# A change to a kernel

A Trainium2 kernel in raw Bass. Each change is traced through the code before it is run; then its result is given, and at the end why.

## The inputs

From the reference program:

~~~python
D_MODEL = 1024
BATCH = 1
SEQ = 256
DEPTH = 2
GRID_W = 64
CTX_LEN = 256
N_MOD = 9
SC_WIDTH = 512
SC_KSIZE = 3
ML_HEADS = 4
ML_DQK = 128
ML_DV = 256
ML_CHUNK = 64
ML_QK_W = ML_HEADS * ML_DQK
ML_V_W = ML_HEADS * ML_DV
DA_HEADS = 4
DA_HALF = 64
DA_DV = 2 * DA_HALF
DA_QK_W = DA_HEADS * 2 * DA_HALF
DA_V_W = DA_HEADS * DA_DV
Q_BLOCK = 128
ROPE_BASE = 10000.0
FFN_HIDDEN = 2816
ALPHA = (2 * DEPTH) ** 0.25
BETA = (8 * DEPTH) ** -0.25
LN_EPS = 1e-5
kernel_name = 'hybrid_conv_mlstm_diffattn_prefix_block'
_drawn_inputs = setup_inputs
def setup_inputs(seed: int = 0) -> dict:
    key = jax.random.key(seed)
    ks = iter(jax.random.split(key, 32))
    def nrm(shape, s):
        return jax.random.normal(next(ks), shape, jnp.float32) * s
    n_in = sum(mixer_split_sizes())
    f_off = 3 * SC_WIDTH + 2 * ML_QK_W + 2 * ML_V_W + 2 * ML_HEADS
    forget_bias = jnp.tile(jnp.linspace(3.0, 6.0, ML_HEADS, dtype=jnp.float32), 2)
    return {
        'x': nrm((BATCH, SEQ, D_MODEL), 1.0),
        'c': nrm((BATCH, D_MODEL), 1.0),
        'ctx': nrm((BATCH, CTX_LEN, D_MODEL), 1.0),
        'c_ctx': nrm((D_MODEL,), 1.0),
        'w_ada': nrm((DEPTH, D_MODEL, N_MOD * D_MODEL), 0.5 * D_MODEL ** -0.5),
        'b_ada': nrm((DEPTH, N_MOD * D_MODEL), 0.02),
        'ln_g': 1.0 + nrm((DEPTH, 3, D_MODEL), 0.02),
        'ln_b': nrm((DEPTH, 3, D_MODEL), 0.02),
        'ffn1_up': nrm((DEPTH, D_MODEL, 2 * FFN_HIDDEN), D_MODEL ** -0.5),
        'ffn1_down': nrm((DEPTH, FFN_HIDDEN, D_MODEL), BETA * FFN_HIDDEN ** -0.5),
        'ffn2_up': nrm((DEPTH, D_MODEL, 2 * FFN_HIDDEN), D_MODEL ** -0.5),
        'ffn2_down': nrm((DEPTH, FFN_HIDDEN, D_MODEL), BETA * FFN_HIDDEN ** -0.5),
        'w_in': nrm((DEPTH, D_MODEL, n_in), D_MODEL ** -0.5),
        'b_in': nrm((DEPTH, n_in), 0.02).at[:, f_off:f_off + 2 * ML_HEADS].add(forget_bias),
        'conv_w': nrm((DEPTH, SC_KSIZE, SC_WIDTH), SC_KSIZE ** -0.5),
        'w_sc': nrm((DEPTH, SC_WIDTH, D_MODEL), BETA * SC_WIDTH ** -0.5),
        'w_ml': nrm((DEPTH, ML_V_W, D_MODEL), BETA * ML_V_W ** -0.5),
        'w_da': nrm((DEPTH, DA_V_W, D_MODEL), BETA * DA_V_W ** -0.5),
        'w_o': nrm((DEPTH, D_MODEL, D_MODEL), BETA * D_MODEL ** -0.5),
        'lam_q1': nrm((DEPTH, DA_HALF), 0.1),
        'lam_k1': nrm((DEPTH, DA_HALF), 0.1),
        'lam_q2': nrm((DEPTH, DA_HALF), 0.1),
        'lam_k2': nrm((DEPTH, DA_HALF), 0.1),
        'da_norm_g': 1.0 + nrm((DEPTH, DA_DV), 0.02),
    }
def setup_inputs(seed=0):
    import zlib
    import numpy as np
    out = dict(_drawn_inputs(seed))
    spreads = {}
    factors = {'lam_q1': 3.371, 'lam_k1': 8.0, 'lam_q2': 8.0, 'lam_k2': 8.0, 'da_norm_g': 45.346}
    for name, (base, spread) in spreads.items():
        noise = np.random.default_rng([zlib.crc32(name.encode()), seed]).standard_normal(out[name].shape)
        drawn = base * np.exp(spread * noise) if base else spread * noise
        out[name] = jnp.asarray(drawn.astype(out[name].dtype))
    for name, factor in factors.items():
        out[name] = (out[name] * factor).astype(out[name].dtype)
    return out
~~~

## The kernel

This version passes the check below. Parts that the changes do not touch are left out, as marked.

~~~python
import math
import numpy as np
import concourse.bass as bass
from concourse import mybir
F32 = mybir.dt.float32
F32R = mybir.dt.float32r
ACT = mybir.ActivationFunctionType
ALU = mybir.AluOpType
AXX = mybir.AxisListType.X
P = 128
D = 1024
KD = D // P
SEG = 256
TOK = 2 * SEG
TT = TOK // P
DEPTH = 2
# ... lines 17 to 21 left out
HEADS = 4
DQK = 128
DA_HALF = 64
ALPHA = (2 * DEPTH) ** 0.25
# ... lines 26 to 36 left out
SEC = {"sb": 0, "cg": 4, "sx": 8, "mq": 12, "mk": 16, "mv": 20, "mo": 28,
       "dq": 36, "dk": 40, "dv": 44, "gs": 48, "gm": 56, "gd": 64}
# ... lines 39 to 44 left out
assert ADA_OF[1, "up0"] + ADA_UP == ADA_OF[1, "down0"] == DEPTH * ADA_BLOCKS - ADA_DOWN[1]
NORMS = 3 * DEPTH
# ... lines 47 to 51 left out
CTX, LAT = (0, slice(0, SEG)), (1, slice(SEG, TOK))
# ... lines 53 to 67 left out
def centre_index(n, k):
    return CENTRED_WO.index(k) if is_wo(n) else k
def before(n, count, first=1):
    return sum(count(m) for m in range(first, n))
# ... lines 72 to 83 left out
def u_count(n, order, k):
    return items_before(n, 0) + len(ITEM) * order + ITEM_OF[k] + 1
# ... lines 86 to 88 left out
    return tile * P + (16 if tile >= 36 else 0)
def bias_at(layer, tile):
    if layer == 0:
# ... lines 92 to 121 stand in the diff
    for h in range(HEADS):
        if layer == DEPTH - 1:
            s3 = order.index(("ml_s", h, 3))
            order[s3], order[s3 + 1] = order[s3 + 1], order[s3]
        elif vector:
            n0 = order.index(("ml_n", h, 0))
            order[n0 - 1:n0 + 2] = order[n0:n0 + 2] + order[n0 - 1:n0]
    return order
ORDERS = [proj_order(layer) for layer in range(DEPTH)]
ROPES = [step[1] for step in ORDERS[0] if step[0] == "rope"]
EVAC_ENGINE = {"mq": "act", "mk": "dve", "mv": "act", "cg": "act", "sx": "dve", "sb": "dve",
               "mo": "act", "dv": "act", "dq": "act", "dk": "act"}
X_ONLY = {"cg", "sx", "sb", "mq", "mo", "dq"}
def proj_plan(order):
    plan, r, n, a, d = {}, 0, 0, 0, 0
    for step in order:
        if step[0] in EVAC_ENGINE:
# ... lines 139 to 141 left out
            a += EVAC_ENGINE[step[0]] == "act"
            d += EVAC_ENGINE[step[0]] == "dve"
    assert n == CH_PROJ
    return plan, r, a, d
def attention_units(layer):
    tiles = range(2 if layer == DEPTH - 1 else 0, TT)
    return [(head, t, range(2 if t < 2 else 4)) for t in tiles for head in range(HEADS)], 16 * layer
# ... lines 149 to 151 left out
    order = []
# ... lines 153 to 170 left out
GATE_ORDERS = [gate_order(layer) for layer in range(DEPTH)]
GATE_KN = {"gs": KD, "gm": KD, "gd": KD, "sc": 4, "ml": 8, "da": 4}
GATE_CHUNKS = [[step for step in order if step[0] in GATE_KN] for order in GATE_ORDERS]
assert [len(a) for a in GATE_CHUNKS] == [6 * KD] * DEPTH
def gate_nth(step):
# ... lines 176 to 184 stand in the diff
def bases():
    out, r, a, d = {}, 0, 4, 4
    for layer in range(DEPTH):
        for name in ("up0", "down0", "proj", "gate", "wo", "up1", "down1"):
            out[layer, name] = (r, a, d)
            kind = name.rstrip("01")
            r += {"up": CH_UP, "down": CH_DOWN, "proj": PROJ_R[layer], "gate": 6 * KD, "wo": CH_WO}[kind]
            a += {"up": KF, "down": 0, "proj": PROJ_A[layer], "gate": 3 * KD, "wo": 0}[kind]
            d += {"up": KF, "down": branches(3 * layer + (1 if name == "down0" else 3)), "proj": PROJ_D[layer],
                  "gate": 3 * KD, "wo": branches(3 * layer + 2)}[kind]
    return out, r
BASES, CHUNKS = bases()
def last_chunks(n):
    return BASES[(n - 1) // 3, "down0" if n % 3 == 1 else "down1"][0] + 4 * KD - 4
APART = {last_chunks(n) + q: (n, q) for n in range(1, NORMS) if not is_wo(n) for q in range(4)}
LATE = BASES[DEPTH - 1, "gate"][0]
assert LATE % RAW == 0
def raw_place(base, c, i=0, step=0):
# ... lines 203 to 206 left out
    before = LATE // RAW if slot < RAW else 0
    return (slot, 16 * (before + (r - LATE) // RAW_LATE + 1) + 16 * step // RAW_LATE * i,
            r - RAW_LATE + 1 + step * i)
def segments(s, n, t0):
    if n == 0:
        found = [(max(s * P, t0), TOK)]
    elif s >= 2:
        found = [(SEG, (s + 1) * P)]
    else:
        found = [(0, (s + 1) * P), (SEG, TOK)] if t0 == 0 else [(SEG, TOK)]
# ... lines 217 to 221 left out
def build(nc, x, c, ctx, c_ctx, w_ada, b_ada, ln_g, ln_b, ffn1_up, ffn1_down, ffn2_up, ffn2_down,
# ... lines 223 to 225 left out
    def at(name, shape, dtype, offset=None):
        size = int(np.prod(shape[1:])) * 4
        if offset is None:
            offset = spot[0]
            spot[0] += (size + 31) // 32 * 32
        return nc.alloc_sbuf_tensor_at(name, shape, dtype, offset=offset)
# ... lines 232 to 242 left out
    mods = at("mods", [P, DEPTH * MODT, 2], F32)
# ... lines 244 to 253 left out
    neg_lam = at("neg_lam", [P, DEPTH], F32)
    lam_e = at("lam_e", [P, DEPTH, 2], F32)
    gate_bias = at("gate_bias", [P, DEPTH], F32)
# ... lines 257 to 260 left out
    region = spot[0] = (spot[0] + P - 1) // P * P
    spot[0] += 96 * 1024
    scr = [at(f"scr{i}", [P, TOK], F32) for i in range(6)]
    assert spot[0] <= 229368, spot[0]
    KB = 1024
    ada_acc = [scr[4][:, :], ada_acc1[:, :]]
    ada_in_up = at("ada_in_up", [P, 2, 2 * BLOCK], F32, region + 88 * KB)
    ada_in_down = at("ada_in_down", [P, 2, 2 * BLOCK], F32, region + 96 * KB)
    g_hi = at("g_hi", [P, KF, TOK], F32R, region)
    g_lo = at("g_lo", [P, KF, TOK], F32R, region + KF * TOK * 4)
    x_in = at("x_in", [P, TT, D], F32, region)
    rows = at("rows", [P, 4, P], F32, region + 16 * KB)
    stage = at("stage", [P, 16, D], F32, region + 24 * KB)
    lam_in = at("lam_in", [P, DEPTH, 4, DA_HALF], F32, region + 20 * KB)
    lam_p = at("lam_p", [P, DEPTH, 2, DA_HALF], F32, region + 22 * KB)
    y_out = at("y_out", [P, 2, D], F32, region)
    ysc_hi = at("ysc_hi", [P, 4, TOK], F32R, region)
    ysc_lo = at("ysc_lo", [P, 4, TOK], F32R, region + 8 * KB)
    yml_hi = at("yml_hi", [P, 8, TOK], F32R, region + 16 * KB)
    yml_lo = at("yml_lo", [P, 8, TOK], F32R, region + 32 * KB)
    vaug = at("vaug", [P, TT, HEADS, 257], F32, region + 16 * KB)
    neg_g = at("neg_g", [P, TOK], F32, region + 33 * KB)
    am = at("am", [P, TT, P], F32, region + 35 * KB)
    em = at("em", [P, TT, 64], F32, region + 37 * KB)
    xt = at("xt", [P, 2, TOK], F32, region + 38 * KB)
    hs = at("hs", [P, 2, SEG], F32, region + 42 * KB)
    hf = at("hf", [P, SEG], F32, region + 44 * KB)
    pw = at("pw", [P, 2, TT, TOK], F32, region + 48 * KB)
    nam = at("nam", [P, TT, 64], F32, region + 45 * KB)
    cgt, cv = scr[0], scr[1]
    zpad = at("zpad", [P, 2, SEG + 2], F32, region + 96 * KB + 4 * 2 * KB)
    dav = at("dav", [P, TT, HEADS, P], F32, region + 48 * KB)
    yda_hi = at("yda_hi", [P, 4, TOK], F32R, region)
    yda_lo = at("yda_lo", [P, 4, TOK], F32R, region + 8 * KB)
    yda_whole = at("yda_whole", [P, 4, TOK], F32, region + 80 * KB)
    gt = [at(f"gt{i}", [P, TOK], F32, region + (64 + 2 * i) * KB) for i in range(8)]
    ht = at("ht", [P, 8, TOK], F32, region + 64 * KB)
    oda = at("oda", [P, TT, HEADS, P], F32, region + 64 * KB)
    ssq = at("ssq", [P, TT, HEADS], F32, region + 72 * KB)
    prob = scr[0:2]
    wgt = prob[0]
    wgt_t = at("wgt_t", [P, TOK], F32, region + 75 * KB)
    junk = at("junk", [P, P], F32, region + 77 * KB)
    z_sofar = [at(f"zp{i}", [P, TOK], F32, region + (56 + 2 * i) * KB) for i in range(4)]
    z_sofar += [at("zp4", [P, TOK], F32, region + 73 * KB), at("zp5", [P, TOK], F32, region + 77 * KB + KB // 2),
                scr[5], ada_acc1]
    gated = [scr[2], scr[3], scr[4], scr[0], scr[1]]
    z_hi = at("z_hi", [P, KD, TOK], F32R, region + 64 * KB)
    z_lo = at("z_lo", [P, KD, TOK], F32R, region + 80 * KB)
    qt = at("qt", [P, HEADS, TOK], F32, region + 80 * KB)
    kt = at("kt", [P, HEADS, TOK], F32, region + 88 * KB)
    dqk = at("dqk", [P, 8, TOK], F32, region + 80 * KB)
    wg_hi = at("wg_hi", [P, KD, P], F32R, region + 56 * KB)
    wg_lo = at("wg_lo", [P, KD, P], F32R, region + 60 * KB)
    apart_hi = at("apart_hi", [P, 6, P], F32R, region + 88 * KB)
    apart_lo = at("apart_lo", [P, 6, P], F32R, region + 92 * KB)
    def value_bank(v):
        return (6 if v < 8 else 4) + v % 2
    def y_number(layer, kind, i):
        return 12 * layer + i + (4 if kind == "mo" else 0)
# ... lines 321 to 369 left out
    x_turned, hi_done, lo_done, chunk_used, evac_act, evac_dve = (
        sem(n) for n in ("x_turned", "hi_done", "lo_done", "chunk_used", "evac_act", "evac_dve"))
# ... lines 372 to 379 left out
    cols_mod, u_hi_done, u_ready, h_ready = (sem(n) for n in ("cols_mod", "u_hi_done", "u_ready", "h_ready"))
    yf_ready, y_hi_done, y_ready = (sem(n) for n in ("yf_ready", "y_hi_done", "y_ready"))
    v_turned, v_placed, rot_done, rope_done = (sem(n) for n in ("v_turned", "v_placed", "rot_done", "rope_done"))
# ... lines 383 to 403 left out
    def t0_of(layer, x_only=True):
# ... lines 405 to 410 left out
        layer, i = (n - 1) // 3, (n - 1) % 3
# ... lines 412 to 420 left out
        layer, i = (n - 1) // 3, (n - 1) % 3
# ... lines 422 to 456 left out
        step = GATE_CHUNKS[layer][n - 4]
# ... lines 458 to 463 left out
    for layer in range(DEPTH):
# ... lines 465 to 472 left out
    def _(sp):
# ... lines 474 to 495 left out
        def up(layer, f):
# ... lines 497 to 512 left out
            if f == 0:
                wait(sp, chunk_used, BASES[layer, "up0"][0])
# ... lines 515 to 561 left out
        for layer in range(DEPTH):
# ... lines 563 to 574 left out
    def _(pe):
# ... lines 576 to 657 left out
        def interleaved(base, n):
            orders = seg_order(n)[0:1] if n == 4 else seg_order(n)
            items = [(order, seg, k) for order, (_, seg) in enumerate(orders) for k in range(KD)]
            for step in range(len(items) + LAG[3]):
                for q in range(4):
# ... lines 663 to 670 left out
                    if q == 0:
                        pe.wait_ge(u_ready, u_count(n, order, k))
# ... lines 673 to 683 left out
        def up(layer, f, n):
            base, a0, d0 = BASES[layer, f"up{f}"]
# ... lines 686 to 691 left out
            def body(i):
                for q in range(4):
                    pe.wait_ge(evac_act if q % 2 == 0 else evac_dve, (a0 if q % 2 == 0 else d0) - 1 + 2 * i + q // 2)
                    chunk(base + q + 4 * i, (base + q) % SPLIT, q, of(u_hi, u_lo, range(KD), t), t)
                    if q == 0 and block is not None and not (isinstance(i, int) and i < 2):
# ... lines 697 to 701 left out
        def down(layer, f):
            base, a0, d0 = BASES[layer, f"down{f}"]
# ... lines 704 to 708 left out
            def part(q, i, cols_of, signal=chunk_used, bank=None, after_k=None, then=None):
                r = base + q + 8 * i
                ks = (LAST_K if is_apart(r) else DOWN_K)[q % 4]
                chunk(r, (base + q) % SPLIT, q // 4 if bank is None else bank, of(g_hi, g_lo, ks, cols_of), cols_of,
                      first=(q % 4 == 0), last=(q % 4 == 3), signal=signal, after_k=after_k, then=then)
            def body(i):
                for q in range(8):
# ... lines 716 to 720 left out
                    if q == 6 and block is not None and isinstance(i, int) and i < ADA_DOWN[layer]:
# ... lines 722 to 728 left out
            if len(segs) == 2:
# ... lines 730 to 735 left out
                if block is not None:
# ... lines 737 to 751 left out
        def proj(layer, step):
            r, n, _, _ = PLANS[layer][step]
            base, a0, d0 = BASES[layer, "proj"]
            t = slice(t0_of(layer, step[0] in X_ONLY), TOK)
            if n >= 4:
                earlier = [m for m in range(n) if PROJ_BANK[m] == PROJ_BANK[n]]
                pe.wait_ge(*proj_done(layer, earlier[-1]))
                if n > BESIDE_ML[-1]:
                    pe.wait_ge(hsum_ready, nth_out(layer, HEADS - 1, TT - 1) + 1)
# ... lines 761 to 766 stand in the diff
            g = 12 * layer + v
            wait(pe, v_placed, g - 1)
            if v == 0:
                pe.wait_ge(gate_act, 5 * layer + 1)
            if v == 8:
                pe.wait_ge(ht_ready, HEADS * (layer + 1))
            for t in range(TT):
                m = pe.transpose(ps[value_bank(v)][:, t * P:(t + 1) * P], scr[4 + v % 2][:, t * P:(t + 1) * P], ident)
            m.then_inc(v_turned, 1)
        def rope(layer, i):
            kind = ("dq", i) if i < 4 else ("dk", i - 4)
            pe.wait_ge(evac_act, BASES[layer, "proj"][1] + PLANS[layer][kind][2] + 1)
            g = 8 * layer + ROPES.index(i)
            wait(pe, rope_done, g - 1)
            pe.matmul(ps[6 + g % 2][:, 0:SEG], rot_w, dqk[:, i, SEG:TOK], start=True, stop=True
                      ).then_inc(rot_done, 1)
        def gates(layer):
            pe.wait_ge(wg_ready, layer + 1)
            for k in range(KD):
                pe.wait_ge(u_ready, u_count(3 * layer + 1, 1, k))
# ... lines 787 to 790 left out
        def gates_turn(layer):
            pe.wait_ge(gate_dve, layer + 1)
            pe.wait_ge(v_placed, 12 * layer + 8)
            for t in range(TT):
                m = pe.transpose(ps[7][:, t * P:(t + 1) * P], gt[0][:, t * P:(t + 1) * P], ident)
            m.then_inc(gate_turn, 1)
        def ml_scores(layer, head, s):
            t0 = t0_of(layer)
            u = HEADS * layer + head
            if s == 0:
# ... lines 801 to 803 left out
                for n in range(2):
                    own, row = slice(64 * n, 64 * n + 64), 64 * n + head
                    m = pe.matmul(ps[4 + n][:, t0:TOK], ident[own, row:row + 1].to_broadcast([64, P]),
                                  neg_g[own, t0:TOK], start=True, stop=True)
                m.then_inc(ng_ready, 1)
                base, a0, d0 = BASES[layer, "proj"]
                pe.wait_ge(evac_act, a0 + PLANS[layer]["mq", head][2] + 1)
                pe.wait_ge(evac_dve, d0 + PLANS[layer]["mk", head][3] + 1)
                wait(pe, hsum_ready, nth_out(layer, head, 0))
            ts = max(t0, SEG if s >= 2 else 0)
            pe.matmul(ps[SCORE_ML[s]][:, ts:TOK], kt[:, head, s * P:(s + 1) * P], qt[:, head, ts:TOK],
                      start=True, stop=True).then_inc(s_ready, 1)
        def turn_h(layer, head, t):
# ... lines 817 to 820 left out
            for e in range(2):
                m = pe.transpose(ps[4 + e][:, t * P:(t + 1) * P], hs[:, t % 2, e * P:(e + 1) * P], ident)
            m.then_inc(h_turned, 1)
        def ml_numerator(layer, head, t):
# ... lines 825 to 827 left out
            u = HEADS * layer + head
# ... lines 829 to 837 left out
        def scores(layer, v):
# ... lines 839 to 841 left out
            if v < HEADS:
# ... lines 843 to 867 left out
        def attention_outputs(layer):
# ... lines 869 to 871 left out
            for head in range(HEADS):
                pe.wait_ge(o_scaled, HEADS * layer + head + 1)
# ... lines 874 to 938 left out
        for layer in range(DEPTH):
# ... lines 940 to 952 left out
    def _(act):
# ... lines 954 to 964 left out
        def ahead(base, c, i=0, step=0, kn=KD):
            r = base + c + SPLIT
            if isinstance(i, int) and r + step * i >= CHUNKS:
                return
            split(r + step * i, r % SPLIT, raw_place(base, c + SPLIT, i, step), kn)
# ... lines 970 to 974 left out
        for n, a in enumerate((lam_q1, lam_k1, lam_q2, lam_k2)):
            act.dma_start(lam_in[:, :, n, :], a.rearrange("l d -> (l d)").partition_broadcast(P)
                          .rearrange("p (l d) -> p l d", l=DEPTH)).then_inc(lam_landed, 16)
        act.wait_ge(zeroed, 2)
        for layer in range(DEPTH):
# ... lines 980 to 992 left out
        def modulate(n, order, ks):
            s, seg = seg_order(n)[order]
            for k in ks:
                if k == 0 and order == 0:
                    act.wait_ge(cols_mod, n + 1)
                item, done = ITEM_OF[k], u_count(n, order, 0) - 1
                if n:
                    act.wait_ge(ln_xn, xn_count(n, order, k))
                if item >= 3:
                    act.wait_ge(u_ready, done + item - 1)
                elif order:
                    act.wait_ge(u_ready, done - 1 if item < 2 else done)
                act.activation(u32_of(k), h[:, k, seg], ACT.Identity, scale=mod_a[:, k, s:s + 1],
                               bias=mod_b[:, k, s:s + 1])
                m = act.activation(u_hi[:, k, seg], h[:, k, seg], ACT.Identity, scale=mod_a[:, k, s:s + 1],
                                   bias=mod_b[:, k, s:s + 1])
                if k == ITEM[item][-1]:
                    m.then_inc(u_hi_done, 1)
# ... lines 1011 to 1015 left out
        def squares(n, ks, order=0):
# ... lines 1017 to 1042 left out
        def up(layer, f):
            base, a0, d0 = BASES[layer, f"up{f}"]
# ... lines 1045 to 1047 left out
            def body(i):
                for q in range(4):
# ... lines 1050 to 1058 left out
                    if q == 2 and block is not None and not (isinstance(i, int) and i < 2):
# ... lines 1060 to 1074 left out
        def down(layer, f):
            base = BASES[layer, f"down{f}"][0]
            block = ADA_OF.get((layer, f"down{f}"))
            n = 3 * layer + 2 * f + 1
            def body(i):
                for q in range(8):
                    ahead(base, q, i, 8, down_kn(q))
                    if q == 6 and block is not None and isinstance(i, int) and i < ADA_DOWN[layer]:
# ... lines 1083 to 1098 left out
            if two:
                deviation(n, 0)
                ahead(base, 4, i, 8)
                modulate(n, 0, (0,))
                ahead(base, 5, i, 8)
                modulate(n, 0, (1,))
                ahead(base, 6, i, 8)
                squares(n, (6,), 1)
                modulate(n, 0, (2, 3))
                ahead(base, 7, i, 8)
                modulate(n, 0, (4, 5))
                squares(n, (7,), 1)
# ... lines 1111 to 1117 stand in the diff
                deviation(n, 0)
                for k in range(KD):
                    act.wait_ge(ln_xn, xn_count(n, 0, k))
# ... lines 1121 to 1123 left out
            act.activation(hi[:, k, t0:TOK], src[:, t0:TOK], ACT.Copy).then_inc(y_hi_done, 1)
        def proj(layer, step):
            kind, i = step
# ... lines 1127 to 1133 stand in the diff
            if kind == "sb":
                split_y(y, scr[2 + y % 2], ysc_hi, i, t0)
                return
            act.wait_ge(chunk_used, base + r + 1)
            ct, cc = bias_at(layer, SEC[kind] + i)
            bias = cols[:, ct, cc:cc + 1]
            if kind == "cg":
                dst, func = cgt[:, t0:TOK], ACT.Identity
                if i:
                    act.wait_ge(evac_dve, d0 + PLANS[layer]["sx", i - 1][3] + 1)
            elif kind == "mq":
                dst, func = qt[:, i, t0:TOK], ACT.Identity
            elif kind in ("mv", "dv"):
                v = i if kind == "mv" else 8 + i
                wait(act, v_turned, 12 * layer + v - 1)
                if v in (8, 9):
                    act.wait_ge(yf_ready, y_number(layer, "sb", 3) + 1)
                dst, func = scr[4 + v % 2][:, t0:TOK], ACT.Identity
            elif kind == "mo":
                dst, func = scr[i % 2][:, t0:TOK], ACT.Tanh
                act.wait_ge(yf_ready, y - 1 if i >= 2 else y_number(layer, "sb", 3) + 1)
            else:
                act.wait_ge(s_ready, TT * (HEADS * layer + i + 1))
                dst, func = dqk[:, i if kind == "dq" else 4 + i, t0:TOK], ACT.Identity
            act.activation(dst, ps[PROJ_BANK[n]][:, t0:TOK], func, bias=bias, scale=0.5 if kind == "mo" else 1.0
                           ).then_inc(evac_act, 1)
        def gates(layer, part):
            if part == 0:
                act.wait_ge(mg_done, layer + 1)
                act.wait_ge(gate_in, 16 * 4 * DEPTH)
# ... lines 1164 to 1169 left out
        def ml_gates(layer):
            act.wait_ge(gate_turn, layer + 1)
            turned = ps[7][:, :].rearrange("p (t n) -> p t n", t=TT)
            act.activation(am[:, :, :], turned, ACT.Copy).then_inc(gate_act, 1)
            act.activation(nam[:, :, :], turned[:, :, 0:64], ACT.Copy, scale=-1.0).then_inc(gate_act, 1)
            act.activation(em[:, :, :], turned[:, :, 64:128], ACT.Exp, scale=-1.0).then_inc(gate_act, 1)
        def ml_scores(layer, head, s):
            t0 = t0_of(layer)
            u = HEADS * layer + head
# ... lines 1179 to 1182 left out
            for n in range(2):
# ... lines 1184 to 1187 left out
                for b, e in found:
                    cuts = [(b, e)]
                    if diag is not None and b <= diag * P < e:
                        own = slice(diag * P, (diag + 1) * P)
                        link(act.activation(xt[:, n, own], ps[4 + n][:, own], ACT.Relu, scale=-1.0,
                                            bias=nam[:, s, row:row + 1]))
                        m = act.activation(xt[:, n, own], xt[:, n, own], ACT.Exp, scale=-1.0)
                        cuts = [(b, diag * P), ((diag + 1) * P, e)]
                    for cb, ce in cuts:
                        if cb < ce:
                            m = act.activation(xt[:, n, cb:ce], ps[4 + n][:, cb:ce], ACT.Exp,
                                               bias=am[:, s, row:row + 1])
                m.then_inc(e_ready, 1)
        def ml_turned(layer, head):
            t0 = t0_of(layer)
            act.wait_ge(h_turned, nth_out(layer, head, TT - 1) + 1)
# ... lines 1204 to 1230 left out
        def head_deviations(layer):
# ... lines 1232 to 1234 left out
            act.activation(ssq[:, first:TT, :], ssq[:, first:TT, :], ACT.Sqrt, scale=1.0 / P, bias=small[:, 0:1]
                           ).then_inc(o_std, 1)
        def attention_high(layer):
            t0 = t0_of(layer)
            base = BASES[layer, "gate"][0]
            act.wait_ge(chunk_used, base + GATE_CHUNKS[layer].index(("sc", KD - 1)) + 1)
            for head in range(HEADS):
                act.wait_ge(yda_f, 4 * layer + head + 1)
                act.activation(yda_hi[:, head, t0:TOK], yda_whole[:, head, t0:TOK], ACT.Copy).then_inc(yda_h, 1)
        def gated_chunk(layer, step):
            kind, k = step
            base, a0, d0 = BASES[layer, "gate"]
            n, t0 = GATE_CHUNKS[layer].index(step), t0_of(layer)
# ... lines 1248 to 1268 left out
            elif kind == "da":
                act.wait_ge(z_sum, KD * layer + k + 1)
                act.activation(z_hi[:, k, t0:TOK], gate_temp(step)[:, t0:TOK], ACT.Copy).then_inc(z_hi_done, 1)
        def mixer(layer):
            t0 = t0_of(layer)
            for step in evacuation_order(ORDERS[layer], layer, vector=False):
                if step[0] in EVAC_ENGINE:
                    proj(layer, step)
                    if step[0] == "mk":
                        residual(3 * layer + 1, (2 * step[1], 2 * step[1] + 1))
                elif step[0] == "gates":
                    gates(layer, step[1])
                elif step[0] == "ml_gates":
                    ml_gates(layer)
                elif step[0] == "ml_s":
                    ml_scores(layer, *step[1:])
                elif step[0] == "ml_t":
                    ml_turned(layer, step[1])
                elif step[0] == "ysplit":
                    split_y(y_number(layer, "mo", step[1]), ht[:, step[1], :], yml_hi, step[1], t0)
# ... lines 1289 to 1297 left out
            base = BASES[layer, "wo"][0]
# ... lines 1299 to 1305 left out
            if len(seg_order(n)) == 2:
# ... lines 1307 to 1310 left out
                modulate(n, 0, (0,))
                ahead(base, 1, 1, 4)
                squares(n, (5,), 1)
                modulate(n, 0, (1, 2))
                squares(n, (6,), 1)
                ahead(base, 2, 1, 4)
                modulate(n, 0, (3,))
                squares(n, (7,), 1)
                ahead(base, 3, 1, 4)
                modulate(n, 0, (4, 5))
                deviation(n, 1)
                modulate(n, 0, (6, 7))
                modulate(n, 1, range(KD))
            else:
# ... lines 1325 to 1331 left out
                modulate(n, 0, (0, 1))
                ahead(base, 3, 1, 4)
                modulate(n, 0, range(2, KD))
# ... lines 1335 to 1337 left out
        for order in range(2):
            modulate(0, order, range(KD))
        for layer in range(DEPTH):
# ... lines 1341 to 1351 left out
    def _(dve):
# ... lines 1353 to 1368 left out
        def ahead(base, c, i=0, step=0, kn=KD):
            r = base + c + SPLIT
            if isinstance(i, int) and r + step * i >= CHUNKS:
                return
            split(r + step * i, r % SPLIT, raw_place(base, c + SPLIT, i, step), kn)
# ... lines 1374 to 1409 left out
        for layer in range(DEPTH):
# ... lines 1411 to 1450 left out
        def low_half(n, order, item):
# ... lines 1452 to 1454 left out
            dve.wait_ge(u_hi_done, u_count(n, order, ks[0]))
# ... lines 1456 to 1459 left out
            dve.tensor_tensor(u_lo[:, k, seg], whole, u_hi[:, k, seg].bitcast(F32), ALU.subtract).then_inc(u_ready, 1)
        def over(a, n):
            return a.unsqueeze(1).to_broadcast([P, n, SEG])
# ... lines 1463 to 1467 left out
        def add_squares(n, ks, order=0):
# ... lines 1469 to 1513 left out
                              ).then_inc(ln_xn, 1)
        def without_mean(n, order):
            variance(n, order)
# ... lines 1517 to 1523 stand in the diff
            low_half(n, order, 0)
# ... lines 1525 to 1534 stand in the diff
            dve.wait_ge(h_ready, KD * (3 * layer + i + 1))
            dve.tensor_scalar(gate[:, :, :], mods[:, m0:m0 + KD, :], factor, None, ALU.mult)
# ... lines 1537 to 1546 left out
        def gate_weights(layer):
            dve.memset(wg_hi[:, :, :].bitcast(F32), 0.0)
            link(dve.memset(wg_lo[:, :, :].bitcast(F32), 0.0))
            dve.wait_ge(wg_landed, 16 * (layer + 1))
            hi, lo = (w[:, :, :].rearrange("p k (q n) -> p k q n", q=4)[:, :, :, 0:4] for w in (wg_hi, wg_lo))
            whole = wg_in[:, :, :].rearrange("p k (q n) -> p k q n", q=4)
            link(dve.tensor_copy(hi, whole))
            dve.tensor_tensor(lo, whole, hi.bitcast(F32), ALU.subtract).then_inc(wg_ready, 1)
        def up(layer, f):
            base, a0, d0 = BASES[layer, f"up{f}"]
# ... lines 1557 to 1559 left out
            def body(i):
                has = block is not None
# ... lines 1562 to 1601 left out
        def down(layer, f):
            base, _, d0 = BASES[layer, f"down{f}"]
# ... lines 1604 to 1608 left out
            def body(i):
                ada = block is not None and i < ADA_DOWN[layer]
# ... lines 1611 to 1634 left out
            if two:
# ... lines 1636 to 1644 left out
                taken = take_mean(n, 0, 0, 4)
                after(taken)
# ... lines 1647 to 1650 left out
                taken = take_mean(n, 0, 4, KD)
# ... lines 1652 to 1658 left out
                after(taken)
# ... lines 1660 to 1666 left out
                add_rest(n, 7, 1)
                add_squares(n, (7,), 1)
                variance(n, 1)
# ... lines 1670 to 1676 stand in the diff
                dve.wait_ge(chunk_used, base + 8 * i + 4)
                late_branch(n, 6, 0, 0)
                add_squares(n, (6,))
                dve.wait_ge(chunk_used, base + 8 * i + 8)
                late_branch(n, 7, LAST_DOWN[1], 0)
                add_rest(n, 7, 0)
                add_squares(n, (7,), 0)
                taken = without_mean(n, 0)
                after(taken[0])
                scaled(n, 0, 0)
                scaled(n, 0, 1)
                after(taken[1])
# ... lines 1689 to 1694 left out
        def proj(layer, step):
            kind, i = step
            base, a0, d0 = BASES[layer, "proj"]
# ... lines 1698 to 1704 stand in the diff
            if kind == "mk":
                dve.wait_ge(chunk_used, base + r + 1)
                dve.tensor_scalar(kt[:, i, :], bank[:, :], bias, DQK ** -0.5, ALU.add, ALU.mult).then_inc(evac_dve, 1)
            elif kind == "sx":
                dve.wait_ge(chunk_used, base + r + 1)
                dve.wait_ge(evac_act, a0 + PLANS[layer]["cg", i][2] + 1)
                if i == 0:
                    link(dve.memset(zpad[:, :, :], 0.0))
                for s, seg in halves(t0):
                    m = dve.scalar_tensor_tensor(zpad[:, s, 1:SEG + 1], bank[:, seg], bias, cgt[:, seg],
                                                 ALU.add, ALU.mult)
                m.then_inc(evac_dve, 1)
                dve.wait_ge(evac_dve, d0 + d + 1)
                tap = [cols[:, 3, 36 + 12 * layer + 4 * j + i:37 + 12 * layer + 4 * j + i] for j in range(3)]
                s0 = t0 // SEG
                z, o = zpad[:, s0:2, :], cv[:, t0:TOK].rearrange("p (s t) -> p s t", t=SEG)
                link(dve.tensor_scalar(o, z[:, :, 0:SEG], tap[0], None, ALU.mult))
                link(dve.scalar_tensor_tensor(o, z[:, :, 1:SEG + 1], tap[1], o, ALU.mult, ALU.add))
                link(dve.scalar_tensor_tensor(o, z[:, :, 2:SEG + 2], tap[2], o, ALU.mult, ALU.add))
            elif kind == "sb":
                dve.wait_ge(chunk_used, base + r + 1)
                dve.scalar_tensor_tensor(scr[2 + y % 2][:, t0:TOK], bank[:, t0:TOK], bias, cv[:, t0:TOK],
                                         ALU.add, ALU.mult).then_inc(evac_dve, 1)
                dve.wait_ge(evac_dve, d0 + d + 1)
                dve.engine_nop().then_inc(yf_ready, 1)
                split_y(y, scr[2 + y % 2], ysc_hi, ysc_lo, i, t0)
            elif kind == "mo":
                dve.wait_ge(evac_act, a0 + a + 1)
                dve.wait_ge(ht_ready, HEADS * layer + i // 2 + 1)
                dve.scalar_tensor_tensor(ht[:, i, t0:TOK], scr[i % 2][:, t0:TOK], 1.0, ht[:, i, t0:TOK],
                                         ALU.add, ALU.mult).then_inc(yf_ready, 1)
        def turn_v(layer, v):
            g = 12 * layer + v
            dve.wait_ge(v_turned, g + 1)
            src = ps[value_bank(v)][:, :].rearrange("p (t n) -> p t n", t=TT)
# ... lines 1740 to 1744 left out
        def rope(layer, i):
            xs = dqk[:, i, SEG:TOK]
            g = 8 * layer + ROPES.index(i)
            dve.wait_ge(rot_done, g + 1)
            wait(dve, rope_done, g)
            if i == ROPES[0]:
                dve.wait_ge(y_ready, y_number(layer, "sb", 3) + 1)
            dve.tensor_tensor(scr[2][:, 0:SEG], ps[6 + g % 2][:, 0:SEG], rope_sin, ALU.mult)
            link(dve.tensor_tensor(xs, xs, rope_cos, ALU.mult))
            dve.tensor_tensor(xs, xs, scr[2][:, 0:SEG], ALU.add).then_inc(rope_done, 1)
        def flip(dst, src):
            dve.tensor_copy(dst[:, 0:SEG], rev(src, 0))
            return dve.tensor_copy(dst[:, SEG:TOK], rev(src, 1))
        def rev(src, s):
            return src[:, s * SEG:(s + 1) * SEG][:, ::-1]
        def gates(layer, part):
            raw_g, lf, ln1, ia, la = gt[1], gt[2], gt[3], gt[4], gt[5]
            ones, fsum, gmax, top = gt[6], gt[7], gt[2], gt[0]
            if part == 0:
                dve.memset(vaug[:, :, :, 256:257], 1.0)
                dve.memset(neg_g[32:64, :], 0.0)
                dve.memset(neg_g[96:128, :], 0.0)
# ... lines 1767 to 1782 left out
            else:
# ... lines 1784 to 1790 left out
                flip(neg_g[64:96, :], gmax[32:64, :]).then_inc(gate_dve, 1)
# ... lines 1792 to 1805 left out
        def ml_numerator(layer, head, t):
# ... lines 1807 to 1825 left out
            dve.scalar_tensor_tensor(hs[:, t % 2, :], num[1][:, 0:256], small[:, 9:10], hf[:, :],
# ... lines 1827 to 1854 left out
        def head_scales(layer):
            first = t0_of(layer) // P
            dve.wait_ge(o_std, layer + 1)
            link(dve.reciprocal(ssq[:, first:TT, :], ssq[:, first:TT, :]))
            for head in range(HEADS):
                own = oda[:, first:TT, head, :]
                dve.tensor_tensor(own, own, ssq[:, first:TT, head:head + 1].to_broadcast([P, TT - first, P]), ALU.mult
# ... lines 1862 to 1882 left out
        def gated_chunk(layer, step):
            kind, k = step
            base, a0, d0 = BASES[layer, "gate"]
            n, t = GATE_CHUNKS[layer].index(step), slice(t0_of(layer), TOK)
# ... lines 1887 to 1906 left out
            ahead(base, n, kn=kn)
            dve.wait_ge(z_hi_done, KD * layer + k + 1)
            dve.tensor_tensor(z_lo[:, k, t], sig, z_hi[:, k, t].bitcast(F32), ALU.subtract).then_inc(z_ready, 1)
        def mixer(layer):
            t0 = t0_of(layer)
            for step in evacuation_order(ORDERS[layer], layer, vector=True):
                if step[0] in EVAC_ENGINE:
                    proj(layer, step)
                elif step[0] == "ysplit":
                    split_y(y_number(layer, "mo", step[1]), ht[:, step[1], :], yml_hi, yml_lo, step[1], t0)
                elif step[0] == "gates":
                    gates(layer, step[1])
                elif step[0] in ("ml_s", "ml_n"):
                    (ml_scores if step[0] == "ml_s" else ml_numerator)(layer, *step[1:])
                elif step[0] in ("turn_v", "rope"):
                    {"turn_v": turn_v, "rope": rope}[step[0]](layer, step[1])
            for step in [("turn_v", 10), ("turn_v", 11)] + GATE_ORDERS[layer]:
# ... lines 1924 to 1934 left out
                elif step[0] == "turn_v":
                    turn_v(layer, step[1])
            gate_columns(layer, 1, 0.5)
            base, _, d0 = BASES[layer, "wo"]
# ... lines 1939 to 1949 left out
            if len(seg_order(n)) == 2:
# ... lines 1951 to 1969 left out
                taken = take_mean(n, 0, 0, 4)
# ... lines 1971 to 1974 left out
                after(taken)
                scaled(n, 0, 0)
                scaled(n, 0, 1)
                taken = take_mean(n, 0, 4, KD)
# ... lines 1979 to 1990 left out
                after(taken)
# ... lines 1992 to 2005 left out
                taken = take_mean(n, 1, 0, 4), take_mean(n, 1, 4, KD)
                all_items(n, 1, taken)
            else:
# ... lines 2009 to 2028 left out
                taken = without_mean(n, 0)
# ... lines 2030 to 2047 left out
        for order in range(2):
# ... lines 2049 to 2052 left out
        for layer in range(DEPTH):
# ... lines 2054 to 2093 left out
~~~

## The check

Each version is built for the chip and then run in the instruction-level simulator with its race detector on. The run must end, and the outputs must be finite and agree with the reference within bounds. A version can fail by a data race, a semaphore race, a deadlock, NaN or inf, wrong values, a read of memory that it has not written, or a refusal by the build. The simulator fills memory that was never written with NaN and refuses most reads of bytes that still belong to an earlier tile.

## Change 1, to the kernel above

~~~diff
--- before.py
+++ after.py
@@ -92,30 +92,28 @@
         return 2, tile
     return (2, 72 + tile) if tile < 36 else (3, tile - 36)
 def proj_order(layer):
-    order = [("mq", i) for i in range(4)]
+    order = [("mq", i) for i in range(4)] + [("cg", 0), ("sx", 0), ("sb", 0), ("cg", 1)]
     for n in range(12):
         order.append(("mk", n) if n < 4 else ("mv", n - 4))
         if n >= 5:
             order.append(("turn_v", n - 5))
         if n in (0, 2, 4, 6):
             order.append(("gates", n // 2))
-    order += [("cg", 0), ("turn_v", 7), ("sx", 0), ("ml_gates", 0), ("sb", 0)]
-    fill = [("cg", 1), ("sx", 1), ("sb", 1), ("cg", 2), ("dq", 0),
-            ("dk", 0), ("sx", 2), ("sb", 2), ("cg", 3), ("dq", 1),
-            ("dk", 1), ("sx", 3), ("sb", 3), ("mo", 0), ("mo", 1),
-            ("mo", 2), ("mo", 3), ("dq", 2), ("dk", 2), ("dq", 3)]
+    order += [("sx", 1), ("turn_v", 7), ("sb", 1), ("ml_gates", 0), ("cg", 2)]
+    fill = [("dq", 0), ("sx", 2), ("sb", 2), ("cg", 3), ("dk", 0),
+            ("dq", 1), ("sx", 3), ("sb", 3), ("dk", 1), ("mo", 0),
+            ("dq", 2), ("mo", 1), ("mo", 2), ("mo", 3), ("dk", 2),
+            ("dq", 3), ("mo", 4), ("mo", 5), ("dk", 3), ("dv", 0)]
     for h in range(HEADS):
         order += [("ml_s", h, s) for s in range(TT)] + fill[0:2]
         order += [("ml_n", h, 0), ("ml_n", h, 1)] + fill[2:3]
         order += [("ml_h", h, 0), ("ml_n", h, 2), ("ml_h", h, 1), ("ml_n", h, 3)] + fill[3:4]
         order += [("ml_h", h, 2), ("ml_h", h, 3), ("ml_t", h)] + fill[4:5]
         del fill[0:5]
-    order += [("dk", 3), ("rope", 0), ("rope", 4)]
-    order += [("mo", 4), ("rope", 1), ("rope", 5), ("ysplit", 0)]
-    order += [("mo", 5), ("rope", 2), ("rope", 6), ("ysplit", 1)]
-    order += [("mo", 6), ("rope", 3), ("rope", 7), ("ysplit", 2)]
-    order += [("dv", 0), ("ysplit", 3), ("mo", 7), ("ysplit", 4)]
-    order += [("dv", 1), ("turn_v", 8), ("ysplit", 5), ("dv", 2), ("turn_v", 9), ("ysplit", 6), ("ysplit", 7), ("dv", 3)]
+    order += [("rope", 0), ("rope", 4), ("mo", 6), ("rope", 1), ("rope", 5), ("ysplit", 0), ("ysplit", 1)]
+    order += [("mo", 7), ("rope", 2), ("rope", 6), ("ysplit", 2), ("ysplit", 3)]
+    order += [("dv", 1), ("turn_v", 8), ("rope", 3), ("rope", 7), ("ysplit", 4), ("ysplit", 5)]
+    order += [("dv", 2), ("turn_v", 9), ("ysplit", 6), ("ysplit", 7), ("dv", 3)]
     return order
 def evacuation_order(order, layer, vector):
     order = list(order)
@@ -176,9 +174,11 @@
     return {"gs": 0, "sc": 0, "gm": KD, "ml": KD, "gd": 2 * KD, "da": 2 * KD}[step[0]] + step[1]
 PLANS, PROJ_R, PROJ_A, PROJ_D = zip(*(proj_plan(order) for order in ORDERS))
 NTH_PROJ = {v[1]: k for k, v in PLANS[0].items()}
-BESIDE_ML = range(16, 39)
-assert [ORDERS[0][ORDERS[0].index(step) - 1][0] for step in (NTH_PROJ[16], NTH_PROJ[19])] == ["turn_v", "ml_s"]
-assert ORDERS[0].index(("ml_t", HEADS - 1)) < ORDERS[0].index(NTH_PROJ[38])
+FIRST_ML = sum(step[0] in EVAC_ENGINE for step in ORDERS[0][:ORDERS[0].index(("ml_s", 0, 0))])
+BESIDE_ML = range(FIRST_ML - 3, FIRST_ML + 5 * HEADS)
+assert [NTH_PROJ[n] for n in (FIRST_ML - 5, FIRST_ML - 4)] == [("mv", 6), ("mv", 7)] and FIRST_ML % 4 == 3
+EARLY_SPLITS = 3
+X_FIRST = ORDERS[0][4:ORDERS[0].index(("mk", 0))]
 PROJ_BANK = [n % (2 if n in BESIDE_ML else 4) for n in range(CH_PROJ)]
 SCORE_ML = (6, 7, 2, 3)
 NUMERATOR = ((6, 7), (2, 3))
@@ -761,6 +761,8 @@
                 chunk(base + r, (base + r) % SPLIT, PROJ_BANK[n], of(u_hi, u_lo, range(KD), t), t)
             elif n == 3:
                 interleaved(base, 3 * layer + 1)
+            if n == 3 + len(X_FIRST):
+                pe.wait_ge(u_ready, u_count(3 * layer + 1, 1, KD - 1))
         def turn_v(layer, v):
             kind, i = ("mv", v) if v < 8 else ("dv", v - 8)
             pe.wait_ge(evac_act, BASES[layer, "proj"][1] + PLANS[layer][kind, i][2] + 1)
@@ -1111,7 +1113,10 @@
                 modulate(n, 0, (6,))
                 deviation(n, 1)
                 modulate(n, 0, (7,))
-                modulate(n, 1, range(KD))
+                for k in range(0, KD, 2):
+                    modulate(n, 1, (k, k + 1))
+                    if n == 4 and k // 2 < EARLY_SPLITS:
+                        ahead(BASES[layer, "proj"][0], k // 2)
                 if f:
                     silu_table()
             else:
@@ -1127,7 +1132,8 @@
             base, a0, d0 = BASES[layer, "proj"]
             r, n, a, d = PLANS[layer][step]
             t0 = t0_of(layer, kind in X_ONLY)
-            ahead(base, r)
+            if layer < DEPTH - 1 or r >= EARLY_SPLITS:
+                ahead(base, r)
             if kind in ("sx", "mk"):
                 return
             y = y_number(layer, kind, i)
@@ -1517,7 +1523,7 @@
             inverse(n, order)
             first = take_mean(n, order, 0, 4)
             return first, take_mean(n, order, 4, KD)
-        def all_items(n, order, taken):
+        def all_items(n, order, taken, splits_of=None):
             after(taken[0])
             scaled(n, order, 0)
             scaled(n, order, 1)
@@ -1525,10 +1531,16 @@
             after(taken[1])
             scaled(n, order, 2)
             low_half(n, order, 1)
+            if splits_of is not None:
+                ahead(splits_of, 0)
             scaled(n, order, 3)
             low_half(n, order, 2)
+            if splits_of is not None:
+                ahead(splits_of, 1)
             scaled(n, order, 4)
             low_half(n, order, 3)
+            if splits_of is not None:
+                ahead(splits_of, 2)
             low_half(n, order, 4)
         def gate_columns(layer, i, factor):
             m0 = gate_mods(layer, i)
@@ -1670,7 +1682,7 @@
                 inverse(n, 1)
                 low_half(n, 0, 4)
                 taken = take_mean(n, 1, 0, 4), take_mean(n, 1, 4, KD)
-                all_items(n, 1, taken)
+                all_items(n, 1, taken, BASES[layer, "proj"][0] if n == 4 else None)
                 if f == 0:
                     gate_weights(layer)
             else:
@@ -1698,7 +1710,8 @@
             r, n, a, d = PLANS[layer][step]
             t0 = t0_of(layer, kind in X_ONLY)
             bank = ps[PROJ_BANK[n]]
-            ahead(base, r)
+            if layer < DEPTH - 1 or r >= EARLY_SPLITS:
+                ahead(base, r)
             y = y_number(layer, kind, i)
             ct, cc = bias_at(layer, SEC[kind] + i)
             bias = cols[:, ct, cc:cc + 1]
~~~

### Trace

1. Hunks, in the diff's order.
 - `proj_order`: `("cg", 0), ("sx", 0), ("sb", 0), ("cg", 1)` move ahead of all `mk` and `mv`; `("sx", 1)` now stands before `("turn_v", 7)`; the fill list and tail are reordered. Touches `cgt`, `cv`, `zpad`, `scr[2..5]`, the PSUM banks of `PROJ_BANK`, and `evac_act`, `evac_dve`, `chunk_used`, `v_turned`.
 - `BESIDE_ML`: derived from `FIRST_ML`; adds `EARLY_SPLITS` and `X_FIRST`.
 - PE `proj`: a `u_ready` wait at n == 3 + len(X_FIRST).
 - ACT `down`: modulates in pairs, with up to three `ahead` calls when n == 4.
 - ACT and DVE `proj`: `ahead` skipped for r < 3 in the last layer.
 - DVE `all_items`: optional `ahead` calls; `down` passes the projection base when n == 4.

2. Numbering. n = 0..3 are mq0..3, then cg0=4, sx0=5, sb0=6, cg1=7, mk0..3=8..11, mv0..7=12..19, sx1=20, sb1=21, cg2=22. `FIRST_ML` is therefore 23, and 23 % 4 == 3. `FIRST_ML - 5` and `- 4` are 18 and 19, which are mv6 and mv7, so the assertions hold. `BESIDE_ML` is range(20, 43): sx1 takes bank 20 % 2 = 0, sb1 bank 1, cg2 bank 0. The fill has 20 items, all of them projections, filling n = 23..42. That agrees with `5 * HEADS`.

3. Early splits. In the last layer n = 4 precedes `proj` of layer 1. ACT calls `ahead(base, 0..2)` after pairs 0, 1 and 2, and DVE calls it three times in `all_items`. Both `proj` functions skip r = 0..2 there only. The counts match, each chunk being split once per engine. For n = 1 `splits_of` is None and the ACT condition is false, matching `layer < DEPTH - 1`. This closes on the count.

4. The new PE wait. `X_FIRST` is ORDERS[0][4:8], four steps, so the wait falls at n == 7, just after cg1's chunk. The next chunk, mk0, reads both segments in layer 1. The X-only chunks before it read segment 1, the first in order as the `interleaved` restriction for n == 4 suggests. The wait needs all of order 1's u; ACT and DVE produce it in `down` before entering their projections, so no cycle appears here. `seg_order` itself is not printed.

5. Memory of the moved `sx`. `zpad = at("zpad", [P, 2, SEG + 2], F32, region + 96 * KB + 4 * 2 * KB)`. The `scr` tiles start at region + 96 KB, 2048 bytes each, so `zpad` starts exactly at `scr[4]`. Its size is 2 * 258 * 4 = 2064 bytes. It covers all 512 floats of `scr[4]` and floats 0..3 of `scr[5]`. The `mv` evacuations write there too: `dst, func = scr[4 + v % 2][:, t0:TOK], ACT.Identity`, with mv not in `X_ONLY`.

6. Does sx0 collide with mv0? sx0 finishes its three taps on DVE, then sb0 and mk0 follow. mv0 is n = 12, bank 0, whose previous user is n = 8, mk0, evacuated by DVE into `evac_dve`. PE waits for that before mv0's matmul, and ACT waits on mv0's `chunk_used`. The taps are linked and precede mk0 on DVE, so this early pair is closed by `pe.wait_ge(*proj_done(layer, earlier[-1]))`.

7. Does sx1 collide with mv6 in `scr[4]`? DVE's list has `("mv", 7), ("turn_v", 6), ("sx", 1), ("turn_v", 7)`. DVE's `turn_v(6)` waits `v_turned` >= 12*layer + 7, after PE has read `scr[4]` for v = 6. The next write by ACT into `scr[4]` is dv0. The `scr[4]` part has its reader done before sx1.

8. Does sx1 collide with mv7 in `scr[5]`? The loop writes `zpad[:, s, 1:SEG + 1]`. For s = 1 this is floats 258 + 1 .. 258 + 256 = 259..514, so floats 512, 513, 514 are `scr[5]` floats 0..2. ACT writes mv7 to `scr[5]` (4 + 7 % 2 = 5), and PE's `turn_v(7)` reads `scr[5][:, 0:P]` for t = 0. `halves(t0)` is not printed, but sx is X-only, so segment s = 1 is needed in every layer.

9. Candidate orders for that pair. DVE's sx1 waits `chunk_used` for sx1's chunk, and `evac_act` for cg1's evacuation, n = 7, far before mv7's. PE issues sx1's matmul before `turn_v(7)`, so sx1's `chunk_used` says nothing about those transposes. That matmul waits for the previous user of bank 0, n = 16 (mv4), not mv7. The preceding `turn_v(6)` on DVE proves only mv6's evacuation and transposes. In the other direction, PE's `turn_v(7)` waits `evac_act` for mv7 and `v_placed` up to the sixth placement; neither includes sx1. ACT's mv7 waits on `v_turned` at 12*layer + 6. No printed wait orders DVE's write of `scr[5]` floats 0..2 against ACT's write or PE's read. The Trainium skill's architecture page states that engines run in parallel and synchronize only by semaphores, so this is a true unordered pair. Before the change, `("turn_v", 7)` stood ahead of the only early sx, and DVE's `turn_v` wait on `v_turned` closed it.

10. Could a left-out line close it? `evacuation_order` begins with `order = list(order)` and then swaps only `ml_s` and `ml_n` items, so it does not move sx1 or `turn_v`. The split calls run a `SPLIT` distance ahead, so `hi_done` of sx1's chunk was raised well before ACT's mv7 evacuation unless that distance is tiny. The printed lines leave the pair open.

11. A second consequence. `if i == 0: link(dve.memset(zpad[:, :, :], 0.0))` clears the padding only at sx0. The pads are floats 0, 257, 258 and 515: `scr[4]` floats 0, 257, 258 and `scr[5]` float 3. mv0..mv7 now overwrite them between sx0 and sx1. The taps `z[:, :, 0:SEG]` and `z[:, :, 2:SEG + 2]` of sx1..sx3 then use value data instead of zeros at segment edges. On a chip, finite but wrong convolution edges would follow on every schedule; the simulator refuses most such reads of bytes that belong to another tile.

12. Weighing. Sizes and assertions hold, and no new cycle was found. Two faults come from one cause, the `zpad` alias: an unordered DVE write against ACT's mv7 write and PE's transpose read of `scr[5]`, and clobbered pads. The race arises in layer 0's projection, long before outputs are compared, so the forecast is that the race detector stops the run there. A refused read of the clobbered pads would likely be the next symptom.

Verdict before the run: it fails with a data race (chance of passing: 3 in 100).

### Result

The version failed with a data race.

~~~text
RaceCondition: Single-core race (core 0)
WRITE(zpad_103) without proper synchronization with prior op READ(scr5_79) which is PE instruction #2660, but this WRITE is only synchronized with PE instructions through #2659.
Prior Instruction I-3588 :  PE Matmult wait:S[v_placed]>=6 out=[dt.float32@ps7_set:[[512, 128], [1, 128]]] in=[dt.float32@con_55_set:[[1154, 128], [1, 128]], dt.float32@scr5_79_set:[[512, 128], [1, 128]]] start_tensor_calc=True stop_tensor_calc=True is_transpose=True tile_size=(128, 128) tile_position=(0, 0) 
Current Instruction I-17119 : DVE TensorScalarPtr out=[dt.float32@zpad_103_set+259:[[516, 128], [1, 256]]] in=[dt.float32@ps0_set+256:[[512, 128], [1, 256]], dt.float32@cols_56_set+265:[[512, 128], [1, 1]], dt.float32@scr0_74_set+256:[[512, 128], [1, 256]]] op0=AluOpType.add reverse0=False op1=AluOpType.mult reverse1=False apply_transpose=False is_tensor_scalar_addr=False is_scalar_tensor_tensor=True is_tensor_tensor_scan=False negate_second_output=False  update:S[evac_dve]++1
~~~

## Trying a fix

Steps 8 and 9 found this: DVE's TensorScalarPtr at `zpad`+259 is `sx` 1, segment 1, and the PE transpose reading `scr5` after `v_placed` >= 6 is `turn_v(7)`. Step 11's lost zeros share the alias. While `zpad` shares these bytes, the repair must supply both order and fresh padding.

~~~diff
--- before.py
+++ after.py
@@ -1722,5 +1722,7 @@
                 dve.wait_ge(chunk_used, base + r + 1)
                 dve.wait_ge(evac_act, a0 + PLANS[layer]["cg", i][2] + 1)
-                if i == 0:
+                if i == 1:
+                    dve.wait_ge(v_turned, 12 * layer + 8)
+                if i < 2:
                     link(dve.memset(zpad[:, :, :], 0.0))
                 for s, seg in halves(t0):
~~~

`v_turned` at 12 * layer + 8 follows the eighth transpose group, and PE issues that group only after ACT's mv7 evacuation, so every `mv` use of `scr[4]` and `scr[5]` is over. The second memset restores the pads until dv0, which waits for sb3. PE's `turn_v(7)` needs only six placements and no result of `sx` 1, so no cycle appears. The main risk is a later fault in the tail or the early splits, hidden until now. Chance of passing: 72 in 100.

The patched version failed with a data race.

~~~text
RaceCondition: Single-core race (core 0)
WRITE(scr0_74) without proper synchronization with prior op READ(scr0_74) which is DVE instruction #1898, but this WRITE is only synchronized with DVE instructions through #1897.
Prior Instruction I-19920 : DVE TensorTensor wait:S[u_hi_done]>=50 out=[dt.float32r@u_lo_51_set+3072:[[4096, 128], [512, 2], [1, 256]]] in=[dt.float32@scr0_74_set:[[512, 128], [1, 512]], dt.float32@u_hi_50_set+3072:[[4096, 128], [512, 2], [1, 256]]] op=AluOpType.subtract  update:S[u_ready]++1
Current Instruction I-15017 : ACT Activation wait:S[chunk_used]>=337 out=[dt.float32@scr0_74_set+256:[[512, 128], [1, 256]]] in=[dt.float32@ps0_set+256:[[512, 128], [1, 256]], dt.float32@cols_56_set+332:[[512, 128], [1, 1]], 1, 0] func=ActivationFunctionType.Identity  update:S[evac_act]++1
~~~

### A second try, on top of the first

The first fault is gone: the message no longer names `zpad`, and an earlier slip of change 1 now shows. The DVE subtract waits for `u_hi_done` >= 50 and writes `u_lo` at 3072, k 6 and 7 of segment 0. That is `low_half(4, 1, 4)`, reading its whole values from `scr0`. The ACT write is the last layer's cg0 into `cgt`, that is `scr[0]`, from column 256, after `chunk_used` >= 337. Moving cg0 ahead of mk0 set it off: mq0..3 and cg0 there read segment 1 only, and PE's new `u_ready` wait stands after cg1's chunk. So cg0's `chunk_used` says nothing about order 1's last low half. ACT must wait for that `u_ready` count itself before cg0. cg1 is covered through sx0's `evac_dve`. Waiting there keeps the early chunks on PE.

~~~diff
--- before.py
+++ after.py
@@ -1148,4 +1148,6 @@
                 if i:
                     act.wait_ge(evac_dve, d0 + PLANS[layer]["sx", i - 1][3] + 1)
+                else:
+                    act.wait_ge(u_ready, u_count(3 * layer + 1, 1, KD - 1))
             elif kind == "mq":
                 dst, func = qt[:, i, t0:TOK], ACT.Identity
~~~

In the last layer the count is 50, raised by the very subtract in the message, so the write of `scr0` follows its read. DVE reaches that increment without any result of cg0: its early splits need only the mq chunks, whose inputs ACT has already produced, so no cycle appears. In layer 0 the mq chunks imply the count already. sx0 and sb0 write scratch on DVE after sx0's wait for cg0's `evac_act`, which follows the subtract. The reordered tail of the last layer remains the main risk. Chance of passing: 77 in 100.

The patched version passed the check.

The run confirms both added waits together, in the simulator and not on a chip. It tested neither wait nor the second `memset` alone. The waits order both reported races rather than quiet the check, and the `memset` restores the padding of step 11. The second try says that the early splits need only the mq chunks. That rests on `SPLIT` and on the body of `split`, which are left out; the run shows only that no deadlock came. Its account of what set the fault off is also incomplete. In the last layer the change moved DVE's `ahead(base, 0..2)` from `proj`, after the last low half, to places before it. A chunk split by these calls no longer implies that low half through `lo_done`; whether cg0's chunk is one of them depends on the left-out lines. Given up is overlap: DVE's `sx` 1 now waits for PE's `turn_v(7)`, and the last layer's cg0 evacuation waits for DVE's last low half. A PE wait for the same `u_ready` count before cg0's chunk would also do, but would hold that chunk back.

## Why change 1 failed

Two rules decide, both from the code's waits and the skill's architecture page: engines run in parallel, and only semaphores order them.

First, a write must be ordered, directly or through other waits, against every other engine's reads and writes of the bytes it covers, an alias's overhang included. Before the change DVE's own `turn_v(7)`, with `dve.wait_ge(v_turned, g + 1)`, preceded every `sx`.

Second, of other engines' work a `chunk_used` count proves only what PE had waited for, directly or through other engines, up to and including that chunk. Before the change the first `cg` followed the `mk` chunks, which read both segments, so its count also implied that DVE had finished its last low half from `scr[0]`. A chunk that reads one segment does not by itself imply anything about the other.

A chip can be harmed too: the DVE write may replace value data before PE reads it.

The trace in hindsight. Steps 8 and 9 decided the first fault.

Step 10 is false in "swaps only `ml_s` and `ml_n` items": each swap also moves a neighbouring fill projection, such as `("dq", 0)` past `("ml_s", 0, 3)` in the last layer. Its conclusion stands, as nothing before `("ml_s", 0, 0)` moves.

Step 4 rested on the unprinted `seg_order`. It saw that the X-only chunks come before PE's new wait, but looked only at what they read and for a cycle, not at ACT's cg0 write into `scr[0]`. So "Two faults come from one cause" in step 12 leaves a third fault out, and that one stopped the second run.

The first result settles the pair with PE's read and does not name the pair with ACT's mv7 write, which steps 9 and 12 also call unordered. Step 10 looked only at the `hi_done` of sx1's own chunk. Before it writes `zpad`, DVE's `sx` 1 calls `ahead(base, r)`, which splits the chunk `SPLIT` further on, and ACT makes that chunk's high half at its own `sx` 1 step, after mv7. If DVE's `split` waits for that `hi_done`, as its use suggests, the pair with ACT is ordered; the body of `split` is not printed. Step 11's clobbered padding was not reached in that run, but it follows from the code; the patched version clears `zpad` again before `sx` 1.

To carry over. When a reordering moves a step ahead of another, list every buffer that shares bytes with what the step reads or writes, overhang included, and check whether the step now behind it carried the wait that kept them apart, even one implied by another engine's count.
